# A change to a kernel

A Trainium2 kernel in raw Bass. Each change is traced through the code before it is run; then its result is given, and at the end why.

## The inputs

From the reference program:

~~~python
D_MODEL = 1024
BATCH = 1
SEQ = 1024
DEPTH = 1
CHUNK = 64
HEAD_DIM = 64
SB_HEADS = D_MODEL // 4 // HEAD_DIM
SB_WIDTH = SB_HEADS * HEAD_DIM
SB_BLOCK = 128
LRU_WIDTH = D_MODEL // 2
LRU_BLOCKS = 8
LRU_BLOCK_DIM = LRU_WIDTH // LRU_BLOCKS
LRU_C = 8.0
CONV_WIDTH = 4
SWA_HEADS = D_MODEL // 4 // HEAD_DIM
SWA_KV_HEADS = 2
SWA_GROUP = SWA_HEADS // SWA_KV_HEADS
SWA_WIDTH = SWA_HEADS * HEAD_DIM
SWA_KV_WIDTH = SWA_KV_HEADS * HEAD_DIM
WINDOW = 128
WINDOW_CHUNKS = WINDOW // CHUNK
REL_BUCKETS = 32
REL_MAX_DIST = 128
D_MIX = SB_WIDTH + LRU_WIDTH + SWA_WIDTH
D_IN = 3 * SB_WIDTH + 2 * LRU_WIDTH + SWA_WIDTH + 2 * SWA_KV_WIDTH
D_FF = 4 * D_MODEL
EPS = 1e-6
NEG_INF = -1e30
kernel_name = "hymba_style_sb_rglru_swa_encoder"
_drawn_inputs = setup_inputs
def setup_inputs(seed: int = 0) -> dict:
    key = jax.random.key(seed)
    ks = jax.random.split(key, 20)
    f32 = jnp.float32
    L = DEPTH
    def nrm(k, shape, scale):
        return jax.random.normal(k, shape, f32) * scale
    def gain(k, shape):
        return 1.0 + 0.05 * jax.random.normal(k, shape, f32)
    a0 = jax.random.uniform(ks[10], (L, LRU_WIDTH), f32, 0.9, 0.999)
    return {
        "x": jax.random.normal(ks[0], (BATCH, SEQ, D_MODEL), f32),
        "g_pre_mix": gain(ks[1], (L, D_MODEL)),
        "w_in": nrm(ks[2], (L, D_MODEL, D_IN), D_MODEL ** -0.5),
        "conv_w": nrm(ks[3], (L, CONV_WIDTH, LRU_WIDTH), CONV_WIDTH ** -0.5),
        "conv_b": nrm(ks[4], (L, LRU_WIDTH), 0.01),
        "lru_wa": nrm(ks[5], (L, LRU_BLOCKS, LRU_BLOCK_DIM, LRU_BLOCK_DIM), LRU_BLOCK_DIM ** -0.5),
        "lru_ba": nrm(ks[6], (L, LRU_WIDTH), 0.01),
        "lru_wx": nrm(ks[7], (L, LRU_BLOCKS, LRU_BLOCK_DIM, LRU_BLOCK_DIM), LRU_BLOCK_DIM ** -0.5),
        "lru_bx": nrm(ks[8], (L, LRU_WIDTH), 0.01),
        "lru_lambda": jnp.log(a0) - jnp.log1p(-a0),
        "swa_sinks": nrm(ks[9], (L, SWA_HEADS), 0.5),
        "rel_bias": nrm(ks[11], (REL_BUCKETS, SWA_HEADS), 0.5),
        "g_group": gain(ks[12], (L, D_MIX)),
        "w_out": nrm(ks[13], (L, D_MIX, D_MODEL), D_MIX ** -0.5),
        "g_post_mix": gain(ks[14], (L, D_MODEL)),
        "g_pre_mlp": gain(ks[15], (L, D_MODEL)),
        "w_ff_in": nrm(ks[16], (L, D_MODEL, D_FF), D_MODEL ** -0.5),
        "w_ff_out": nrm(ks[17], (L, D_FF, D_MODEL), D_FF ** -0.5),
        "g_post_mlp": gain(ks[18], (L, D_MODEL)),
    }
def setup_inputs(seed=0):
    import zlib
    import numpy as np
    out = dict(_drawn_inputs(seed))
    spreads = {}
    factors = {'lru_ba': 41.591, 'lru_bx': 29.392, 'swa_sinks': 200.0}
    for name, (base, spread) in spreads.items():
        noise = np.random.default_rng([zlib.crc32(name.encode()), seed]).standard_normal(out[name].shape)
        drawn = base * np.exp(spread * noise) if base else spread * noise
        out[name] = __import__('jax').numpy.asarray(drawn.astype(out[name].dtype))
    for name, factor in factors.items():
        out[name] = (out[name] * factor).astype(out[name].dtype)
    return out
~~~

## The kernel

This version passes the check below. Parts that the changes do not touch are left out, as marked.

~~~python
import math
from contextlib import ExitStack
import numpy as np
import concourse.bass as bass
from concourse import mybir
F32 = mybir.dt.float32
F32R = mybir.dt.float32r
U32 = mybir.dt.uint32
ALU = mybir.AluOpType
ACT = mybir.ActivationFunctionType
AX_X = mybir.AxisListType.X
P = 128
BANK = 512
S = 1024
D = 1024
HEAD = 64
CHUNK = 64
DFF = 4 * D
LRU_TILES = 4
# ... lines 20 to 24 left out
SCALE = 1.0 / math.sqrt(HEAD)
GELU_C = 2.0 * math.sqrt(2.0 / math.pi)
TOK = S // P
KD = D // P
HALVES = S // BANK
GRANULE = 256
IN_COLS = [768, 1024, 1280, 1536, 0, 256, 512, 1792, 2048]
N_IN = len(IN_COLS)
OUT_K = 4
N_OUT = 4
FF_STEP = 512
N_STEPS = DFF // FF_STEP
G0 = N_IN + N_OUT
# ... lines 38 to 47 left out
def encoder_layer(nc, x, g_pre_mix, w_in, conv_w, conv_b, lru_wa, lru_ba, lru_wx, lru_bx,
# ... lines 49 to 52 left out
    with ExitStack() as ctx:
        K = 1024
        base = (nc.sbuf_base + 31) // 32 * 32
        ACT_AT, W_AT, STAGE_AT, Y_AT, X_AT, WORK_AT, CONST_AT = (
# ... lines 57 to 59 left out
        def at(name, shape, offset, dt=F32):
            return nc.alloc_sbuf_tensor_at(name, shape, dt, offset=offset)
# ... lines 62 to 65 left out
        def sem(name):
            return ctx.enter_context(nc.semaphore(name))
        act_hi = at("act_hi", [P, KD, S], ACT_AT, F32R)
        act_lo = at("act_lo", [P, KD, S], ACT_AT + 32 * K, F32R)
        vtok = at("vtok", [P, TOK, 256], ACT_AT)
        cvtok = at("cvtok", [P, TOK, P], ACT_AT + 8 * K)
        cvshift = at("cvshift", [P, TOK, P], ACT_AT + 12 * K)
# ... lines 73 to 82 stand in the diff
        junk_tail = at("junk_tail", [P, D], ACT_AT + 32 * K)
        w_hi = at("w_hi", [P, 2, 2048], W_AT, F32R)
# ... lines 85 to 87 left out
        xr = at("xr", [P, 10, S], X_AT)
        f_hi = at("f_hi", [P, OUT_K, S], X_AT, F32R)
        f_lo = at("f_lo", [P, OUT_K, S], X_AT + 16 * K, F32R)
        relu = at("relu", [P, 2, S], X_AT + 32 * K)
        work = at("work", [P, 6, S], WORK_AT)
        f_sq = at("f_sq", [P, 2, S], WORK_AT)
        ident = const("ident", P)
# ... lines 95 to 97 left out
        g_pre_mix_c = const("g_pre_mix_c", KD)
        g_pre_mlp_c = const("g_pre_mlp_c", KD)
        g_group_c = const("g_group_c", KD)
# ... lines 101 to 116 left out
        rstd = const("rstd", 3 * TOK)
# ... lines 118 to 123 left out
        rel_row = work[0:4, 1, 0:REL_SPAN + 1]
        flip = work[0:CHUNK, 3, 0:P]
# ... lines 126 to 132 stand in the diff
        gate_w_zero, gate_w_loaded = sem("gate_w_zero"), sem("gate_w_loaded")
        rel_summed, rel_copied, rel_stored, rel_back = (
            sem("rel_summed"), sem("rel_copied"), sem("rel_stored"), sem("rel_back"))
        band_ready, band_copied = sem("band_ready"), sem("band_copied")
# ... lines 137 to 143 left out
        proj_ready, proj_copied = sem("proj_ready"), sem("proj_copied")
# ... lines 145 to 149 left out
        v_turned, v_copied, cv_shifted = sem("v_turned"), sem("v_copied"), sem("cv_shifted")
        win_scores, win_max, win_exp, win_probs = (
            sem("win_scores"), sem("win_max"), sem("win_exp"), sem("win_probs"))
        win_turned, win_pt, win_out, win_copied = (
# ... lines 154 to 161 stand in the diff
            sem("mix_hi"), sem("mix_lo"))
        y_ready, y_added = sem("y_ready"), sem("y_added")
        xb_loaded = [sem(f"xb_loaded{i}") for i in range(2)]
# ... lines 165 to 181 left out
        sv_t = [y[:, 4, :], y[:, 5, :]]
        cq_t = [y[:, 6, :], y[:, 7, :]]
        ck_t, cv_t = xr[:, 8, :], xr[:, 9, :]
        o_t = [work[:, 0, :], work[:, 1, :], *[xr[:, 4 + c, :] for c in range(LRU_TILES)],
               work[:, 2, :], work[:, 3, :]]
        def w_slot(t, slot, kind):
            v = t[:, slot, :]
            return (v.rearrange("p (k n) -> p k n", k=KD) if kind == "in"
# ... lines 190 to 195 stand in the diff
            return 4 * g + 3 + n
        def slot_free(eng, g, q=None, m=None):
# ... lines 198 to 208 left out
        SB = [(p, half, j, max(0, P * j - BANK * half))
              for p in range(2) for half in range(HALVES)
              for j in reversed(range(4 * (half + 1)))]
        def first_of_chain(s):
            return s == 0 or SB[s][:2] != SB[s - 1][:2]
        def last_of_chain(s):
            return s == len(SB) - 1 or SB[s][:2] != SB[s + 1][:2]
        def chain_of(s):
            return 2 * SB[s][0] + SB[s][1]
        def diagonal(s):
            return SB[s][2] * P >= SB[s][1] * BANK
        def masked(eng, s, raw, on_diagonal):
            if diagonal(s):
# ... lines 222 to 229 stand in the diff
                if not (isinstance(piece, int) and piece < 2):
                    sp.wait_ge(w_lo_ready, piece - 1)
                sp.dma_start(dst, src).then_inc(stage_loaded[slot], 16)
# ... lines 233 to 237 left out
            def load_out(g, w, rows, col):
                for s in range(2):
                    half_granule(stage[:, s, :].rearrange("p (k n) -> p k n", k=2),
                                 w[bass.ds(rows[s], 2 * P), col:col + BANK]
                                 .rearrange("(k p) n -> p k n", p=P), 2 * g + s, s)
# ... lines 243 to 247 left out
            for g in range(2, N_IN):
                load_in(g, w_in[0], IN_COLS[g])
                if g == 2:
                    sp.wait_ge(rel_copied, 1)
                    sp.dma_start(rel_dram, rel_row).then_inc(rel_stored, 16)
                    sp.wait_ge(rel_stored, 16)
                    sliding = bass.AP(rel_dram.tensor, 0, [[1, CHUNK], [REL_SPAN + 1, 4], [1, P]])
                    sp.dma_start(rel_slide, sliding).then_inc(rel_back, 16)
# ... lines 256 to 262 stand in the diff
            sp.wait_ge(mix_lo, KD)
# ... lines 264 to 270 stand in the diff
            load_in(G0 + 1, w_ff_in[0], GRANULE)
            for i in range(TOK):
                sp.wait_ge(h_ready, i + 1)
                sp.dma_start(h_dram[P * i:P * (i + 1), :], y[:, i, :]).then_inc(h_stored, 16)
# ... lines 275 to 287 left out
            sp.wait_ge(hid_ready, 8 * N_STEPS)
            sp.dma_start(h_back[:, :, :], h_dram.rearrange("(i p) d -> p i d", p=P))\
                .then_inc(h_loaded, 16)
            for i in range(TOK):
# ... lines 292 to 298 stand in the diff
            def after(ins):
                n[0] += 1
                ins.then_inc(pool_step, 1)
                pool.wait_ge(pool_step, n[0])
# ... lines 303 to 315 left out
            for c in range(LRU_TILES):
                g = xr[:, 4 + c, :]
                poly = work[:, 4, :]
                pool.wait_ge(proj_copied, tile_copied(2 + c // 2, c % 2))
                if c:
                    pool.wait_ge(gelu_used, c)
# ... lines 322 to 330 stand in the diff
                return nc.gpsimd.affine_select(out=t, in_=t, compare_op=ALU.is_gt, fill=0.0,
                                               base=0, pattern=[[0, 2], [1, P]],
                                               channel_multiplier=-1)
            def weights_mask(s):
                if diagonal(s):
                    b, c0 = s % 2, SB[s][3]
# ... lines 337 to 357 stand in the diff
                pool.wait_ge(y_scaled, i + 1)
# ... lines 359 to 367 left out
        def _(pe):
# ... lines 369 to 416 left out
            def token_major(slot, a_hi, a_lo, s, ks, bank, first=0, last=OUT_K - 1):
                whi, wlo = w_slot(w_hi, slot, "out"), w_slot(w_lo, slot, "out")
                for k in ks:
                    toks = slice(P * s, P * (s + 1))
                    mm = three_passes(ps[:, bank, :],
                                      (a_hi[:, k, toks], a_lo[:, k, toks]),
                                      (whi[:, k, :], wlo[:, k, :]), k == first, k == last)
                return mm
# ... lines 425 to 455 left out
            def group_sums(grp, bank, squares):
                tiles = GROUPS[grp]
                pe.wait_ge(grp_sq, sum(len(x) for x in GROUPS[:grp + 1]))
                for n in range(len(tiles)):
                    for i in range(TOK):
                        mm = nc.tensor.matmul(ps[:, bank, i:i + 1],
                                              squares[n][:, P * i:P * (i + 1)], ones[:, :],
# ... lines 463 to 487 stand in the diff
                    i, e = divmod(c, 2)
                    lo = max(0, CHUNK * (c - 1))
                    off = P - min(P, CHUNK * (c + 1) - lo)
                    mm = nc.tensor.matmul(
                        ps[CHUNK * e:CHUNK * (e + 1), b + i // 4,
                           P * (i % 4) + off:P * (i % 4 + 1)],
                        qt[rows, CHUNK * c:CHUNK * (c + 1)], ck_t[rows, lo:CHUNK * (c + 1)],
                        start=True, stop=True)
# ... lines 496 to 501 stand in the diff
                    mm = nc.tensor.transpose(ps[:, 4 + i // 4, P * (i % 4):P * (i % 4 + 1)],
                                             swa_p[:, h % 2, i, :], ident[:, :])
                mm.then_inc(win_turned, 1)
            def window_out(h):
# ... lines 506 to 511 left out
                for c in range(2 * TOK):
                    i, e = divmod(c, 2)
                    v = cvtok if e else cvshift
                    mm = nc.tensor.matmul(
                        ps[HEAD * (h % 2):HEAD * (h % 2 + 1), 6 + i // 4,
                           P * (i % 4) + CHUNK * e:P * (i % 4) + CHUNK * (e + 1)],
                        v[:, i, HEAD * kv:HEAD * (kv + 1)],
# ... lines 519 to 528 stand in the diff
                if s < 2:
# ... lines 530 to 532 left out
                for a in range(2):
                    rows = slice(HEAD * a, HEAD * (a + 1))
                    mm = nc.tensor.matmul(ps[:, 2 * (s % 2) + a, c0:],
                                          sk_t[p][rows, P * j:P * (j + 1)],
                                          sq_t[p][rows, BANK * half + c0:BANK * (half + 1)],
# ... lines 538 to 606 stand in the diff
                    if first and a == 0:
# ... lines 608 to 638 left out
        def _(act):
            n_step = [0]
            def after(ins):
                n_step[0] += 1
                ins.then_inc(act_step, 1)
                act.wait_ge(act_step, n_step[0])
            def split_hi(g, slot, q=None, m=None):
                slot_free(act, g, q, m)
                for s in range(2):
                    act.wait_ge(stage_loaded[s], 16 * (g + 1))
                    nc.scalar.copy(w_hi[:, slot, 1024 * s:1024 * (s + 1)], stage[:, s, :])\
                        .then_inc(w_hi_ready, 1)
# ... lines 651 to 672 left out
            def group_rsqrt(grp):
                cols = slice(TOK * grp, TOK * (grp + 1))
                act.wait_ge(grp_var, grp + 1)
                after(nc.scalar.activation(ln_var[:, cols], var[:, cols], ACT.Ln))
                nc.scalar.activation(rs0[:, cols], ln_var[:, cols], ACT.Exp, scale=-0.5)\
                    .then_inc(grp_rs0, 1)
            def round_inputs(first, half, gain):
                for k in range(KD):
                    t = first + KD * half + k
                    act.wait_ge(xt_ready, t + 1)
# ... lines 683 to 693 stand in the diff
                                 (lam_c, lru_lambda)):
                    act.dma_start(dst[:, :], src[0].rearrange("(c p) -> p c", p=P))\
                        .then_inc(consts_loaded, 16)
# ... lines 697 to 702 left out
            for m, w in enumerate((lru_wa, lru_wx)):
                for blk in range(2 * LRU_TILES):
                    r = HEAD * (blk % 2)
# ... lines 706 to 712 stand in the diff
            for i in range(4):
# ... lines 714 to 762 left out
            act.wait_ge(v_turned, 1)
            nc.scalar.preload_act_table_set("natural_log_exp_and_others")
            for b in range(4):
# ... lines 766 to 773 stand in the diff
                nc.scalar.activation(swa_p[:, b], swa_p[:, b], ACT.Exp).then_inc(win_exp, 1)
# ... lines 775 to 782 stand in the diff
                nc.scalar.copy(swa_pt[:, h % 2].rearrange("p i k -> p (i k)"),
                               ps[:, 4:6, :].rearrange("p b n -> p (b n)")).then_inc(win_pt, 1)
                if h % 2:
# ... lines 786 to 798 stand in the diff
                                     ps[:, 2 * (s % 2):2 * (s % 2) + 2, c0:], ACT.Exp)\
                    .then_inc(w_raw, 1)
# ... lines 801 to 808 stand in the diff
                act.wait_ge(z_abs, s + 1)
                after(nc.scalar.activation(e, e, ACT.Exp))
                nc.scalar.activation(e, e, ACT.Ln, bias=1.0).then_inc(sp_ln, 1)
                if s:
# ... lines 813 to 834 stand in the diff
            for j in range(4):
                act.wait_ge(y_added, banks_out(3) + 4 * (j + 1))
# ... lines 837 to 874 left out
        def _(dve):
            n_step = [0]
            def after(ins):
                n_step[0] += 1
                ins.then_inc(dve_step, 1)
                dve.wait_ge(dve_step, n_step[0])
            def split_lo(g, slot):
                for s in range(2):
                    dve.wait_ge(w_hi_ready, 2 * g + s + 1)
                    cols = slice(1024 * s, 1024 * (s + 1))
                    nc.vector.tensor_tensor(w_lo[:, slot, cols], stage[:, s, :],
                                            w_hi[:, slot, cols].bitcast(F32), ALU.subtract)\
                        .then_inc(w_lo_ready, 1)
# ... lines 888 to 899 left out
            def group_variance(grp, bank):
                cols = slice(TOK * grp, TOK * (grp + 1))
                dve.wait_ge(grp_sum, grp + 1)
                nc.vector.tensor_scalar(var[:, cols], ps[:, bank, 0:TOK],
                                        1.0 / (P * len(GROUPS[grp])), EPS, ALU.mult, ALU.add)\
                    .then_inc(grp_var, 1)
            def group_rsqrt(grp):
                dve.wait_ge(grp_rs0, grp + 1)
                after(newton(slice(TOK * grp, TOK * (grp + 1))))
            def rest_inputs(first, half, gain):
                for k in range(KD):
                    t = first + KD * half + k
                    dve.wait_ge(u_hi_ready, t + 1)
                    toks = slice(BANK * half, BANK * (half + 1))
                    nc.vector.scalar_tensor_tensor(
# ... lines 915 to 926 stand in the diff
            after(nc.vector.tensor_scalar(neg_decay_c[:, :], decay_c[:, :], -LRU_C, None, ALU.mult))
            nc.vector.tensor_scalar(decay_c[:, :], decay_c[:, :], LRU_C, None,
                                    ALU.mult).then_inc(lam_done, 1)
# ... lines 930 to 932 left out
            def convolution(c):
# ... lines 934 to 943 left out
                for lag in range(1, CONV_WIDTH):
                    after(ins)
                    ins = nc.vector.scalar_tensor_tensor(
# ... lines 947 to 969 left out
            def copy_scaled(g, half, n):
# ... lines 971 to 980 left out
                for dst, rows in parts:
                    ins = nc.vector.scalar_tensor_tensor(out=dst, in0=src[rows, :], scalar=scale,
# ... lines 983 to 985 left out
            for g in range(N_IN):
# ... lines 987 to 994 left out
                if 2 <= g < 2 + LRU_TILES:
# ... lines 996 to 1008 stand in the diff
                m = m_row[:, TOK * b:TOK * (b + 1)]
# ... lines 1010 to 1028 left out
            def window_norm(h):
# ... lines 1030 to 1033 left out
                after(nc.vector.tensor_reduce(d, s, AX_X, ALU.add))
                after(nc.vector.tensor_tensor(d, d, sink_e[:, TOK * b:TOK * (b + 1)], ALU.add))
# ... lines 1036 to 1081 stand in the diff
                                               in1=row_g, op0=ALU.mult, op1=ALU.mult)\
                    .then_inc(inc, 1)
            def norm_pair(j, ready, inc):
# ... lines 1085 to 1117 stand in the diff
            rest_inputs(2 * KD, 1, g_pre_mlp_c)
            dve.wait_ge(rs_row_ready, 2)
# ... lines 1120 to 1186 left out
~~~

## The check

Each version is built for the chip and then run in the instruction-level simulator with its race detector on. The run must end, and the outputs must be finite and agree with the reference within bounds. A version can fail by a data race, a semaphore race, a deadlock, NaN or inf, wrong values, a read of memory that it has not written, or a refusal by the build. The simulator fills memory that was never written with NaN and refuses most reads of bytes that still belong to an earlier tile.

## Change 1, to the kernel above

~~~diff
--- before.py
+++ after.py
@@ -73,10 +73,14 @@
         sb_e = at("sb_e", [P, 2, 2, BANK], ACT_AT + 16 * K)
         sb_l = at("sb_l", [P, 2, 2, BANK], ACT_AT + 24 * K)
         sb_w = at("sb_w", [P, 2, 2, BANK], ACT_AT + 32 * K)
-        neg_tri = at("neg_tri", [P, P], ACT_AT + 60 * K)
-        neg_ones = at("neg_ones", [P, P], ACT_AT + 61 * K)
+        neg_raw = at("neg_raw", [P, 2, P], ACT_AT + 8 * K)
+        neg_tri = at("neg_tri", [P, P], ACT_AT + 9 * K, F32R)
+        neg_ones = at("neg_ones", [P, P], ACT_AT + 9 * K + 512, F32R)
         x_again = at("x_again", [P, 4, D], ACT_AT + 16 * K)
-        sb_later = at("sb_later", [P, 2, BANK], ACT_AT + 40 * K)
+        sb_carry = at("sb_carry", [P, 2, BANK], ACT_AT + 12 * K)
+        sb_hi = at("sb_hi", [P, 2, 2, BANK], ACT_AT + 40 * K, F32R)
+        sb_lo = at("sb_lo", [P, 2, 2, BANK], ACT_AT + 24 * K, F32R)
+        y_early = at("y_early", [P, 4, D], ACT_AT + 48 * K)
         swa_p = at("swa_p", [P, 2, TOK, P], ACT_AT + 44 * K)
         swa_pt = at("swa_pt", [P, 2, TOK, P], ACT_AT + 52 * K)
         h_back = at("h_back", [P, TOK, D], ACT_AT)
@@ -126,7 +130,7 @@
         rel_slide = work[0:CHUNK, 2, 0:4 * P].rearrange("p (h k) -> p h k", h=4)
         ps = ctx.enter_context(nc.psum_tensor("ps", [P, 8, BANK], F32))
         x_loaded = [sem(f"x_loaded{i}") for i in range(2)]
-        consts_loaded = sem("consts_loaded")
+        gain_loaded, consts_loaded = sem("gain_loaded"), sem("consts_loaded")
         stage_loaded = [sem(f"stage_loaded{i}") for i in range(2)]
         w_hi_ready, w_lo_ready = sem("w_hi_ready"), sem("w_lo_ready")
         tables_ready, flip_ready = sem("tables_ready"), sem("flip_ready")
@@ -154,8 +158,11 @@
             sem("win_turned"), sem("win_pt"), sem("win_out"), sem("win_copied"))
         z_ready, z_abs, sp_ln, log_raw, log_masked = (
             sem("z_ready"), sem("z_abs"), sem("sp_ln"), sem("log_raw"), sem("log_masked"))
-        expo_ready, later_ready, w_raw, w_masked, pv_done, o_copied = (
-            sem("expo_ready"), sem("later_ready"), sem("w_raw"), sem("w_masked"),
+        log_hi, log_lo, carry_ready, carry_copied, carry_added, neg_ready = (
+            sem("log_hi"), sem("log_lo"), sem("carry_ready"), sem("carry_copied"),
+            sem("carry_added"), sem("neg_ready"))
+        expo_ready, w_raw, w_masked, pv_done, o_copied = (
+            sem("expo_ready"), sem("w_raw"), sem("w_masked"),
             sem("pv_done"), sem("o_copied"))
         grp_sq, grp_sum, grp_var, grp_rs0, mix_hi, mix_lo = (
             sem("grp_sq"), sem("grp_sum"), sem("grp_var"), sem("grp_rs0"),
@@ -190,6 +197,11 @@
                     else v.rearrange("p (k n) -> p k n", k=OUT_K))
         GROUPS = ((2, 3, 4, 5), (6, 7), (0, 1))
         Y0 = 6 * TOK
+        N_EARLY = 9
+        def bank_out(n):
+            return 5 if n < N_EARLY else 4 + n % 4
+        def early(s):
+            return max(0, N_EARLY * (s - 2) // (len(SB) - 2))
         def banks_out(n):
             return TOK * (n if n <= 2 else 2 * n - 2)
         def tile_copied(g, n):
@@ -222,8 +234,11 @@
                 eng.wait_ge(on_diagonal, sum(diagonal(r) for r in range(s + 1)))
             else:
                 eng.wait_ge(raw, s + 1)
-        def summed(s):
+        def carries(s):
             return sum(not last_of_chain(r) for r in range(s + 1))
+        def adds(s):
+            return sum(not first_of_chain(r) for r in range(s + 1))
+        SPLIT_STEP = next((s for s in range(len(SB)) if early(s) >= TOK), len(SB))
         @block.sync
         def _(sp):
             def half_granule(dst, src, piece, slot):
@@ -256,7 +271,8 @@
             for n in range(2):
                 load_out(N_IN + n, w_out[0], (2 * P, 4 * P), 512 * n)
             load_out(N_IN + 2, w_out[0], (6 * P, 0), 0)
-            sp.wait_ge(y_ready, 1)
+            load_out(N_IN + 3, w_out[0], (6 * P, 0), 512)
+            sp.wait_ge(expo_ready, len(SB))
             for i in range(4):
                 sp.dma_start(x_again[:, i, :], x[0, P * i:P * (i + 1), :])\
                     .then_inc(xb_loaded[0], 16)
@@ -264,7 +280,6 @@
             for i in range(4):
                 sp.dma_start(work[:, i, :], x[0, P * (i + 4):P * (i + 5), :])\
                     .then_inc(xb_loaded[1], 16)
-            load_out(N_IN + 3, w_out[0], (6 * P, 0), 512)
             sp.wait_ge(grp_var, 3)
             sp.dma_start(work[:, 4, :], g_post_mix.partition_broadcast(P)).then_inc(rows_loaded, 16)
             load_in(G0, w_ff_in[0], 0)
@@ -292,7 +307,7 @@
                 sp.wait_ge(out_ready, i + 1)
                 sp.dma_start(out[0, P * i:P * (i + 1), :], y[:, i, :]).then_inc(out_stored, 16)
             sp.wait_ge(out_stored, 16 * TOK)
-        N_CONST_LOADS = 11
+        N_CONST_LOADS = 10
         @block.gpsimd
         def _(pool):
             n = [0]
@@ -322,9 +337,9 @@
                 after(nc.gpsimd.tensor_tensor(poly, g, g, ALU.mult))
                 after(nc.gpsimd.tensor_scalar(poly, poly, 0.044715, 1.0, ALU.mult, ALU.add))
                 nc.gpsimd.tensor_tensor(poly, poly, g, ALU.mult).then_inc(gelu_poly, 1)
-            pool.wait_ge(v_turned, 2)
-            after(nc.gpsimd.memset(neg_ones[:, :], -1.0))
-            nc.gpsimd.affine_select(out=neg_tri[:, :], in_=neg_ones[:, :], compare_op=ALU.is_ge,
+            pool.wait_ge(win_out, 4)
+            after(nc.gpsimd.memset(neg_raw[:, 1, :], -1.0))
+            nc.gpsimd.affine_select(out=neg_raw[:, 0, :], in_=neg_raw[:, 1, :], compare_op=ALU.is_ge,
                                     fill=0.0, base=0, pattern=[[-1, P]],
                                     channel_multiplier=1).then_inc(tables_ready, 1)
             def keep_before(t):
@@ -337,21 +352,11 @@
                     pool.wait_ge(w_raw, s + 1)
                     keep_before(sb_w[:, b, :, c0:c0 + P]).then_inc(w_masked, 1)
             for s, (p, half, j, c0) in enumerate(SB):
-                b = s % 2
-                if first_of_chain(s):
-                    if s:
-                        pool.wait_ge(expo_ready, s)
-                    after(nc.gpsimd.memset(sb_later[:, :, :], 0.0))
                 if diagonal(s):
                     pool.wait_ge(log_raw, s + 1)
-                    keep_before(sb_l[:, b, :, c0:c0 + P]).then_inc(log_masked, 1)
+                    keep_before(sb_l[:, s % 2, :, c0:c0 + P]).then_inc(log_masked, 1)
                 if s:
                     weights_mask(s - 1)
-                if not last_of_chain(s):
-                    masked(pool, s, log_raw, log_masked)
-                    pool.wait_ge(expo_ready, s + 1)
-                    nc.gpsimd.tensor_tensor(sb_later[:, :, c0:], sb_later[:, :, c0:],
-                                            sb_l[:, b, :, c0:], ALU.add).then_inc(later_ready, 1)
             weights_mask(len(SB) - 1)
             for i in range(TOK):
                 pool.wait_ge(xb_loaded[i // 4], 64)
@@ -463,25 +468,25 @@
                                               start=n == 0 and i == 0, stop=n == len(tiles) - 1,
                                               skip_group_check=True)
                 mm.then_inc(grp_sum, 1)
-            pe.wait_ge(proj_copied, 4 * N_IN)
-            group_sums(0, 2, [xr[:, c, :] for c in range(4)])
-            for i in range(TOK):
-                for a in range(2):
-                    mm = nc.tensor.transpose(ps[:, 4 + i // 2, 256 * (i % 2) + P * a:
-                                                256 * (i % 2) + P * (a + 1)],
-                                             sv_t[a][:, P * i:P * (i + 1)], ident[:, :])
-            mm.then_inc(v_turned, 1)
-            for i in range(TOK):
-                mm = nc.tensor.transpose(ps[:, i // 4, P * (i % 4):P * (i % 4 + 1)],
-                                         cv_t[:, P * i:P * (i + 1)], ident[:, :])
-            mm.then_inc(v_turned, 1)
+            def turn_v():
+                for i in range(TOK):
+                    for a in range(2):
+                        mm = nc.tensor.transpose(ps[:, 4 + i // 2, 256 * (i % 2) + P * a:
+                                                    256 * (i % 2) + P * (a + 1)],
+                                                 sv_t[a][:, P * i:P * (i + 1)], ident[:, :])
+                mm.then_inc(v_turned, 1)
+                for i in range(TOK):
+                    mm = nc.tensor.transpose(ps[:, 2 + i // 4, P * (i % 4):P * (i % 4 + 1)],
+                                             cv_t[:, P * i:P * (i + 1)], ident[:, :])
+                mm.then_inc(v_turned, 1)
             def window_scores(h):
                 kv, qt = h // 2, cq_t[h % 2]
                 rows = slice(HEAD * kv, HEAD * (kv + 1))
                 b = 2 * (h % 2)
-                pe.wait_ge(v_copied, 6)
+                if h == 0:
+                    pe.wait_ge(proj_copied, 4 * N_IN)
                 if h == 1:
-                    pe.wait_ge(grp_var, 1)
+                    pe.wait_ge(v_copied, 6)
                 if h >= 2:
                     pe.wait_ge(win_max, h - 1)
                 for c in range(2 * TOK):
@@ -496,6 +501,8 @@
                 mm.then_inc(win_scores, 1)
             def window_turn(h):
                 pe.wait_ge(win_probs, h + 1)
+                if h == 0:
+                    pe.wait_ge(grp_var, 1)
                 if h >= 1:
                     pe.wait_ge(win_pt, h)
                 for i in range(TOK):
@@ -519,10 +526,13 @@
                         swa_pt[:, h % 2, i, CHUNK * e:CHUNK * (e + 1)], start=True, stop=True)
                 mm.then_inc(win_out, 1)
             window_scores(0)
+            turn_v()
+            window_scores(1)
+            group_sums(0, 4, [xr[:, c, :] for c in range(4)])
             for h in range(4):
-                if h < 3:
-                    window_scores(h + 1)
                 window_turn(h)
+                if h < 2:
+                    window_scores(h + 2)
                 window_out(h)
             def scores(s):
                 p, half, j, c0 = SB[s]
@@ -538,69 +548,90 @@
                                           start=True, stop=False, skip_group_check=True)
                 mm.then_inc(z_ready, 1)
             def exponents(s):
-                p, half, j, c0 = SB[s]
-                masked(pe, s, log_raw, log_masked)
-                if not first_of_chain(s):
-                    pe.wait_ge(later_ready, summed(s - 1))
+                c0 = SB[s][3]
+                pe.wait_ge(log_lo, s + 1)
                 for a in range(2):
-                    bank = ps[:, 2 * (s % 2) + a, :]
-                    first = first_of_chain(s)
-                    mm = nc.tensor.matmul(bank[:, c0:], neg_tri[:, :], sb_l[:, s % 2, a, c0:],
-                                          start=False, stop=first, skip_group_check=True)
-                    if not first:
-                        c1 = SB[s - 1][3]
-                        mm = nc.tensor.matmul(bank[:, c1:], neg_ones[:, :], sb_later[:, a, c1:],
-                                              start=False, stop=True, skip_group_check=True)
+                    for part in (sb_hi, sb_lo):
+                        mm = nc.tensor.matmul(ps[:, 2 * (s % 2) + a, c0:], neg_tri[:, :],
+                                              part[:, s % 2, a, c0:], start=False,
+                                              stop=part is sb_lo, skip_group_check=True)
                 mm.then_inc(expo_ready, 1)
+            def carry(s):
+                c0 = SB[s][3]
+                if adds(s):
+                    pe.wait_ge(carry_copied, adds(s))
+                elif s == 0:
+                    pe.wait_ge(win_copied, 2)
+                for a in range(2):
+                    for part in (sb_hi, sb_lo):
+                        mm = nc.tensor.matmul(ps[:, 6 + a, c0:], neg_ones[:, :],
+                                              part[:, s % 2, a, c0:],
+                                              start=first_of_chain(s) and part is sb_hi,
+                                              stop=part is sb_lo, skip_group_check=True)
+                mm.then_inc(carry_ready, 1)
             def weighted(s):
                 p, half, j, c0 = SB[s]
                 masked(pe, s, w_raw, w_masked)
                 if first_of_chain(s):
-                    if chain_of(s) >= 2:
-                        pe.wait_ge(o_copied, chain_of(s) - 1)
+                    if chain_of(s):
+                        pe.wait_ge(o_copied, chain_of(s))
                     else:
                         pe.wait_ge(win_pt, 4)
                 for a in range(2):
                     mm = nc.tensor.matmul(
-                        ps[HEAD * a:HEAD * (a + 1), 4 + chain_of(s) % 2, c0:],
+                        ps[HEAD * a:HEAD * (a + 1), 4, c0:],
                         vtok[:, j, P * p + HEAD * a:P * p + HEAD * (a + 1)],
                         sb_w[:, s % 2, a, c0:], start=first_of_chain(s),
                         stop=last_of_chain(s), skip_group_check=True)
                 mm.then_inc(pv_done, 1)
+            def recurrent_out(n):
+                g, s = divmod(n, TOK)
+                if s == 0:
+                    pe.wait_ge(w_lo_ready, 2 * (N_IN + g + 1))
+                if n == 0:
+                    pe.wait_ge(mix_lo, 4)
+                    pe.wait_ge(grp_var, 2)
+                elif n < N_EARLY:
+                    pe.wait_ge(y_added, n)
+                elif n < N_EARLY + 4:
+                    if n == N_EARLY:
+                        pe.wait_ge(y_added, N_EARLY)
+                        pe.wait_ge(carry_copied, adds(len(SB) - 1))
+                    if bank_out(n) == 4:
+                        pe.wait_ge(o_copied, 4)
+                else:
+                    pe.wait_ge(y_added, n - 3)
+                token_major((N_IN + g) % 2, f_hi, f_lo, s, range(OUT_K), bank_out(n))\
+                    .then_inc(y_ready, 1)
             scores(0)
-            pe.wait_ge(tables_ready, 2)
+            pe.wait_ge(neg_ready, 2)
             for s in range(len(SB)):
                 if s + 1 < len(SB):
                     scores(s + 1)
+                if s and not last_of_chain(s - 1):
+                    carry(s - 1)
                 exponents(s)
                 if s:
                     weighted(s - 1)
                 if s == 1:
-                    pe.wait_ge(win_copied, 2)
-                    group_sums(1, 6, [work[:, 4, :], work[:, 5, :]])
+                    group_sums(1, 5, [work[:, 4, :], work[:, 5, :]])
+                for n in range(early(s), early(s + 1)):
+                    recurrent_out(n)
             weighted(len(SB) - 1)
-            for g in range(N_OUT):
+            for n in range(N_EARLY, 2 * TOK):
+                recurrent_out(n)
+            group_sums(2, 0, [work[:, 4, :], work[:, 5, :]])
+            for g in range(2, N_OUT):
                 slot = (N_IN + g) % 2
                 pe.wait_ge(w_lo_ready, 2 * (N_IN + g + 1))
-                pe.wait_ge(mix_lo, 4 * (g // 2 + 1))
+                pe.wait_ge(mix_lo, KD)
                 for s in range(TOK):
-                    n = banks_out(g) + (s if g < 2 else 2 * s)
-                    if n == 0:
-                        pe.wait_ge(grp_var, 2)
-                        pe.wait_ge(o_copied, 4)
-                    elif n >= 4:
-                        pe.wait_ge(y_added, n - 3)
-                    if g < 2:
-                        token_major(slot, f_hi, f_lo, s, range(OUT_K), 4 + n % 4)\
+                    n = banks_out(g) + 2 * s
+                    for part in range(2):
+                        pe.wait_ge(y_added, n + part - 3)
+                        token_major(slot, act_hi, act_lo, s, (2 * part, 2 * part + 1),
+                                    bank_out(n + part), first=2 * part, last=2 * part + 1)\
                             .then_inc(y_ready, 1)
-                        continue
-                    token_major(slot, act_hi, act_lo, s, (0, 1), 4 + n % 4, last=1)\
-                        .then_inc(y_ready, 1)
-                    pe.wait_ge(y_added, n - 2)
-                    token_major(slot, act_hi, act_lo, s, (2, 3), 4 + (n + 1) % 4, first=2)\
-                        .then_inc(y_ready, 1)
-                if g == 0:
-                    group_sums(2, 0, [work[:, 4, :], work[:, 5, :]])
             def mlp_step(q, first):
                 for a in range(2):
                     g = G0 + 4 * q + a
@@ -683,11 +714,13 @@
                     nc.scalar.activation(act_hi[:, k, BANK * half:BANK * (half + 1)],
                                          ps[:, 4 + t % 4, :], ACT.Copy, scale=gain[:, k:k + 1])\
                         .then_inc(u_hi_ready, 1)
+            with nc.allow_non_contiguous_dma(reason="one element a partition"):
+                act.dma_start(g_pre_mix_c[:, :], g_pre_mix[0].rearrange("(k p) -> p k", p=P))\
+                    .then_inc(gain_loaded, 16)
             act.dma_start(onehot_c, onehot).then_inc(consts_loaded, 16)
             act.dma_start(rel_c[0:REL_BUCKETS, :], rel_bias).then_inc(consts_loaded, 16)
             with nc.allow_non_contiguous_dma(reason="small vectors of one element a partition"):
-                for dst, src in ((g_pre_mix_c, g_pre_mix), (g_pre_mlp_c, g_pre_mlp),
-                                 (g_group_c, g_group)):
+                for dst, src in ((g_pre_mlp_c, g_pre_mlp), (g_group_c, g_group)):
                     act.dma_start(dst[:, :], src[0].rearrange("(k p) -> p k", p=P))\
                         .then_inc(consts_loaded, 16)
                 for dst, src in ((conv_b_c, conv_b), (ba_c, lru_ba), (bx_c, lru_bx),
@@ -706,7 +739,7 @@
                     act.dma_start(gate_w[r:r + HEAD, m, blk // 2, r:r + HEAD], w[0, blk])\
                         .then_inc(gate_w_loaded, 16)
             nc.scalar.preload_act_table_set("natural_log_exp_and_others")
-            act.wait_ge(consts_loaded, 16 * N_CONST_LOADS)
+            act.wait_ge(gain_loaded, 16)
             round_inputs(0, 0, g_pre_mix_c)
             split_hi(0, 0)
             act.wait_ge(eps_ready, 1)
@@ -766,8 +799,7 @@
                 nc.scalar.copy(vtok[:, 2 * b:2 * b + 2, :], ps[:, 4 + b, :]).then_inc(v_copied, 1)
             act.wait_ge(v_turned, 2)
             for b in range(2):
-                nc.scalar.copy(cvtok[:, 4 * b:4 * b + 4, :], ps[:, b, :]).then_inc(v_copied, 1)
-            group_rsqrt(0)
+                nc.scalar.copy(cvtok[:, 4 * b:4 * b + 4, :], ps[:, 2 + b, :]).then_inc(v_copied, 1)
             def window_exp(h):
                 b = h % 2
                 act.wait_ge(win_max, h + 1)
@@ -775,8 +807,10 @@
                 nc.scalar.activation(sink_e[:, TOK * b:TOK * (b + 1)],
                                      m_row[:, TOK * b:TOK * (b + 1)], ACT.Exp, scale=-1.0,
                                      bias=sink_c[:, h:h + 1]).then_inc(win_exp, 1)
+            window_exp(0)
+            window_exp(1)
+            group_rsqrt(0)
             for h in range(4):
-                window_exp(h)
                 act.wait_ge(win_turned, h + 1)
                 if h >= 2:
                     act.wait_ge(win_out, h - 1)
@@ -786,13 +820,20 @@
                     act.wait_ge(win_out, h + 1)
                     nc.scalar.copy(o_t[6 + h // 2], ps[:, 6:8, :].rearrange("p b n -> p (b n)"))\
                         .then_inc(win_copied, 1)
+                if h < 2:
+                    window_exp(h + 2)
+                nc.scalar.activation(f_hi[:, h, :], o_t[2 + h], ACT.Copy,
+                                     scale=g_group_c[:, 2 + h:3 + h]).then_inc(mix_hi, 1)
             act.wait_ge(win_copied, 2)
             for n in range(2):
                 nc.scalar.activation(work[:, 4 + n, :], o_t[6 + n], ACT.Square)\
                     .then_inc(grp_sq, 1)
             def weights_exp(s):
                 c0 = SB[s][3]
-                act.wait_ge(expo_ready, s + 1)
+                if first_of_chain(s):
+                    act.wait_ge(expo_ready, s + 1)
+                else:
+                    act.wait_ge(carry_added, adds(s))
                 if s >= 2:
                     act.wait_ge(pv_done, s - 1)
                 nc.scalar.activation(sb_w[:, s % 2, :, c0:],
@@ -801,8 +842,16 @@
             def output_copy(s):
                 p, half = SB[s][:2]
                 act.wait_ge(pv_done, s + 1)
-                nc.scalar.copy(o_t[p][:, BANK * half:BANK * (half + 1)],
-                               ps[:, 4 + chain_of(s) % 2, :]).then_inc(o_copied, 1)
+                nc.scalar.copy(o_t[p][:, BANK * half:BANK * (half + 1)], ps[:, 4, :])\
+                    .then_inc(o_copied, 1)
+            def round_log(s):
+                c0 = SB[s][3]
+                masked(act, s, log_raw, log_masked)
+                nc.scalar.copy(sb_hi[:, s % 2, :, c0:], sb_l[:, s % 2, :, c0:])\
+                    .then_inc(log_hi, 1)
+            act.wait_ge(tables_ready, 2)
+            for t, dst in enumerate((neg_tri, neg_ones)):
+                nc.scalar.copy(dst[:, :], neg_raw[:, t, :]).then_inc(neg_ready, 1)
             for s in range(len(SB)):
                 c0 = SB[s][3]
                 e = sb_e[:, s % 2, :, c0:]
@@ -813,22 +862,27 @@
                     weights_exp(s - 1)
                 if s >= 2 and last_of_chain(s - 2):
                     output_copy(s - 2)
+                round_log(s)
+                if not first_of_chain(s):
+                    c1 = SB[s - 1][3]
+                    act.wait_ge(carry_ready, carries(s - 1))
+                    if adds(s) > 1:
+                        act.wait_ge(carry_added, adds(s) - 1)
+                    nc.scalar.copy(sb_carry[:, :, c1:], ps[:, 6:8, c1:]).then_inc(carry_copied, 1)
                 if s == 4:
                     group_rsqrt(1)
-                if s % 2 and s // 2 in range(1, 1 + LRU_TILES):
-                    k = s // 2 - 1
-                    nc.scalar.activation(f_hi[:, k, :], o_t[2 + k], ACT.Copy,
-                                         scale=g_group_c[:, 2 + k:3 + k]).then_inc(mix_hi, 1)
+                if s == SPLIT_STEP:
+                    split_hi(N_IN + 2, N_IN % 2)
             weights_exp(len(SB) - 1)
             output_copy(len(SB) - 1)
-            act.wait_ge(grp_var, 2)
             act.wait_ge(o_copied, 4)
-            for n in range(2):
-                nc.scalar.activation(work[:, 4 + n, :], o_t[n], ACT.Square).then_inc(grp_sq, 1)
             for n, k in enumerate((6, 7, 0, 1)):
                 nc.scalar.activation(act_hi[:, n, :], o_t[k], ACT.Copy,
                                      scale=g_group_c[:, k:k + 1]).then_inc(mix_hi, 1)
-            split_hi(N_IN + 2, N_IN % 2)
+            for n in range(2):
+                nc.scalar.activation(work[:, 4 + n, :], o_t[n], ACT.Square).then_inc(grp_sq, 1)
+            if SPLIT_STEP == len(SB):
+                split_hi(N_IN + 2, N_IN % 2)
             group_rsqrt(2)
             split_hi(N_IN + 3, (N_IN + 1) % 2)
             split_hi(G0, G0 % 2)
@@ -915,12 +969,13 @@
                         out=act_lo[:, k, toks], in0=ps[:, 4 + t % 4, :], scalar=gain[:, k:k + 1],
                         in1=act_hi[:, k, toks].bitcast(F32), op0=ALU.mult, op1=ALU.subtract)\
                         .then_inc(u_lo_ready, 1)
+            dve.wait_ge(gain_loaded, 16)
+            rest_inputs(0, 0, g_pre_mix_c)
+            split_lo(0, 0)
             dve.wait_ge(consts_loaded, 16 * N_CONST_LOADS)
             nc.vector.tensor_scalar(lam_t[:, :].bitcast(U32), lam_c[:, :].bitcast(U32), SIGN, None,
                                     ALU.bitwise_or).then_inc(lam_abs, 1)
             after(nc.vector.tensor_scalar(decay_c[:, :], lam_c[:, :], -1.0, 0.0, ALU.mult, ALU.max))
-            rest_inputs(0, 0, g_pre_mix_c)
-            split_lo(0, 0)
             rsqrt(slice(0, TOK), 1)
             dve.wait_ge(lam_ln, 1)
             after(nc.vector.tensor_tensor(decay_c[:, :], decay_c[:, :], lam_t[:, :], ALU.add))
@@ -996,13 +1051,13 @@
                     convolution(g - 2)
                 copy_scaled(g, 1, 1)
                 split_lo(g + 2, g % 2)
-            group_variance(0, 2)
-            dve.wait_ge(v_copied, 6)
-            nc.vector.memset(cvshift[0:CHUNK, 0, :], 0.0).then_inc(cv_shifted, 1)
-            nc.vector.tensor_copy(cvshift[0:CHUNK, 1:TOK, :], cvtok[CHUNK:P, 0:TOK - 1, :])\
-                .then_inc(cv_shifted, 1)
-            nc.vector.tensor_copy(cvshift[CHUNK:P, :, :], cvtok[0:CHUNK, :, :])\
-                .then_inc(cv_shifted, 1)
+            def shift_v():
+                dve.wait_ge(v_copied, 6)
+                nc.vector.memset(cvshift[0:CHUNK, 0, :], 0.0).then_inc(cv_shifted, 1)
+                nc.vector.tensor_copy(cvshift[0:CHUNK, 1:TOK, :], cvtok[CHUNK:P, 0:TOK - 1, :])\
+                    .then_inc(cv_shifted, 1)
+                nc.vector.tensor_copy(cvshift[CHUNK:P, :, :], cvtok[0:CHUNK, :, :])\
+                    .then_inc(cv_shifted, 1)
             def window_max(h):
                 b = h % 2
                 s = swa_p[:, b]
@@ -1036,46 +1091,77 @@
                 after(nc.vector.reciprocal(d, d))
                 nc.vector.tensor_tensor(s, s, d.unsqueeze(2).to_broadcast([P, TOK, P]),
                                         ALU.mult).then_inc(win_probs, 1)
+            def rest_group(n, k, hi, lo, at_k):
+                dve.wait_ge(mix_hi, n + 1)
+                nc.vector.scalar_tensor_tensor(
+                    out=lo[:, at_k, :], in0=o_t[k], scalar=g_group_c[:, k:k + 1],
+                    in1=hi[:, at_k, :].bitcast(F32), op0=ALU.mult, op1=ALU.subtract)\
+                    .then_inc(mix_lo, 1)
+            window_max(0)
+            shift_v()
+            window_max(1)
+            group_variance(0, 4)
             for h in range(4):
-                window_max(h)
                 window_norm(h)
+                if h == 0:
+                    group_rsqrt(0)
+                if h < 2:
+                    window_max(h + 2)
+                rest_group(h, h + 2, f_hi, f_lo, h)
             def minus_abs(s):
                 c0 = SB[s][3]
                 dve.wait_ge(z_ready, s + 1)
                 nc.vector.tensor_scalar(sb_e[:, s % 2, :, c0:].bitcast(U32),
                                         ps[:, 2 * (s % 2):2 * (s % 2) + 2, c0:].bitcast(U32),
                                         SIGN, None, ALU.bitwise_or).then_inc(z_abs, 1)
-            def rest_group(n, k, hi, lo, at_k):
-                dve.wait_ge(mix_hi, n + 1)
-                nc.vector.scalar_tensor_tensor(
-                    out=lo[:, at_k, :], in0=o_t[k], scalar=g_group_c[:, k:k + 1],
-                    in1=hi[:, at_k, :].bitcast(F32), op0=ALU.mult, op1=ALU.subtract)\
-                    .then_inc(mix_lo, 1)
+            def recurrent_row(n):
+                g, s = divmod(n, TOK)
+                dve.wait_ge(y_ready, n + 1)
+                dst = (y_early if s < 4 else y)[:, s, BANK * g:BANK * (g + 1)]
+                nc.vector.tensor_scalar(dst, ps[:, bank_out(n), :], rstd[:, s:s + 1], None,
+                                        ALU.mult).then_inc(y_added, 1)
             minus_abs(0)
             for s in range(len(SB)):
                 c0 = SB[s][3]
                 dve.wait_ge(sp_ln, s + 1)
                 if s >= 2:
-                    dve.wait_ge(later_ready, summed(s - 2))
+                    dve.wait_ge(carry_ready, carries(s - 2))
                     dve.wait_ge(expo_ready, s - 1)
                 nc.vector.scalar_tensor_tensor(
                     out=sb_l[:, s % 2, :, c0:], in0=ps[:, 2 * (s % 2):2 * (s % 2) + 2, c0:],
                     scalar=0.0, in1=sb_e[:, s % 2, :, c0:], op0=ALU.max, op1=ALU.add)\
                     .then_inc(log_raw, 1)
                 if s + 1 < len(SB):
-                    if s >= 1:
-                        dve.wait_ge(log_raw, s)
+                    dve.wait_ge(log_raw, s + 1)
                     minus_abs(s + 1)
+                dve.wait_ge(log_hi, s + 1)
+                nc.vector.tensor_tensor(sb_lo[:, s % 2, :, c0:], sb_l[:, s % 2, :, c0:],
+                                        sb_hi[:, s % 2, :, c0:].bitcast(F32), ALU.subtract)\
+                    .then_inc(log_lo, 1)
+                if s:
+                    for n in range(early(s - 1), early(s)):
+                        recurrent_row(n)
+                if not first_of_chain(s):
+                    c1 = SB[s - 1][3]
+                    dve.wait_ge(expo_ready, s + 1)
+                    dve.wait_ge(carry_copied, adds(s))
+                    z = ps[:, 2 * (s % 2):2 * (s % 2) + 2, c1:]
+                    nc.vector.tensor_tensor(z, z, sb_carry[:, :, c1:], ALU.add)\
+                        .then_inc(carry_added, 1)
                 if s == 1:
-                    group_rsqrt(0)
-                if s == 3:
-                    group_variance(1, 6)
+                    group_variance(1, 5)
                 if s == 5:
                     group_rsqrt(1)
-                if s % 2 and s // 2 in range(1, 1 + LRU_TILES):
-                    rest_group(s // 2 - 1, s // 2 + 1, f_hi, f_lo, s // 2 - 1)
-            for n, k in enumerate((6, 7, 0, 1)):
-                rest_group(4 + n, k, act_hi, act_lo, n)
+                if s == SPLIT_STEP:
+                    split_lo(N_IN + 2, N_IN % 2)
+            for i, n in enumerate(range(early(len(SB) - 1), 2 * TOK)):
+                recurrent_row(n)
+                if i < 4:
+                    rest_group(4 + i, (6, 7, 0, 1)[i], act_hi, act_lo, i)
+            if SPLIT_STEP == len(SB):
+                split_lo(N_IN + 2, N_IN % 2)
+            group_variance(2, 0)
+            group_rsqrt(2)
             def scaled_row(i, row_g, inc):
                 row = y[:, i, :]
                 nc.vector.scalar_tensor_tensor(out=row, in0=row, scalar=rstd[:, i:i + 1],
@@ -1085,33 +1171,27 @@
                 rsqrt(slice(2 * j, 2 * j + 2), ready)
                 for i in (2 * j, 2 * j + 1):
                     scaled_row(i, work[:, 4, :], inc)
-            for g in range(N_OUT):
+            for g in range(2, N_OUT):
                 cols = slice(BANK * (g % 2), BANK * (g % 2 + 1))
                 for s in range(TOK):
-                    for grp in ((0,) if g < 2 else (1, 2)):
-                        n = banks_out(g) + (s if g < 2 else 2 * s + grp - 1)
+                    for grp in (1, 2):
+                        n = banks_out(g) + 2 * s + grp - 1
                         dve.wait_ge(y_ready, n + 1)
-                        r = rstd[:, TOK * grp + s:TOK * grp + s + 1]
-                        if grp == 0:
-                            nc.vector.tensor_scalar(y[:, s, cols], ps[:, 4 + n % 4, :], r, None,
-                                                    ALU.mult).then_inc(y_added, 1)
-                        else:
-                            if grp == 2:
-                                dve.wait_ge(y_added, n)
-                            nc.vector.scalar_tensor_tensor(
-                                out=y[:, s, cols], in0=ps[:, 4 + n % 4, :], scalar=r,
-                                in1=y[:, s, cols], op0=ALU.mult, op1=ALU.add)\
-                                .then_inc(y_added, 1)
+                        if grp == 2 or s >= 4:
+                            dve.wait_ge(y_added, n)
+                        nc.vector.scalar_tensor_tensor(
+                            out=y[:, s, cols], in0=ps[:, bank_out(n), :],
+                            scalar=rstd[:, TOK * grp + s:TOK * grp + s + 1],
+                            in1=(y_early if grp == 1 and s < 4 else y)[:, s, cols],
+                            op0=ALU.mult, op1=ALU.add).then_inc(y_added, 1)
                     if g == 3 and s % 2 and s > 1:
                         if s == 3:
                             dve.wait_ge(rows_loaded, 16)
                         norm_pair(s // 2 - 1, s // 2 + 1, y_scaled)
                 if g < N_OUT - 1:
-                    split_lo(N_IN + g + 2, (N_IN + g) % 2)
-                if g == 0:
-                    group_variance(2, 0)
-                if g == 1:
-                    group_rsqrt(2)
+                    split_lo(N_IN + g + 1, (N_IN + g + 1) % 2)
+                else:
+                    split_lo(G0, G0 % 2)
             norm_pair(3, 5, y_scaled)
             rest_inputs(2 * KD, 0, g_pre_mlp_c)
             rsqrt(slice(0, TOK), 6)
~~~

### Trace

1. Diff in order.
 - Buffers: `neg_raw` ACT+8K to 9K, `neg_tri` and `neg_ones` (F32R) 9K to 10K, `sb_carry` 12K to 16K, `sb_hi` 40K to 48K, `sb_lo` 24K to 32K (the bytes of `sb_l`), `y_early` 48K to 64K. `sb_later` goes.
 - Semaphores: `gain_loaded`, `log_hi`, `log_lo`, `carry_ready`, `carry_copied`, `carry_added`, `neg_ready`.
 - Helpers: `bank_out`, `early`, `carries`, `adds`, `SPLIT_STEP`.
 - Sync: `load_out(N_IN + 3)` moves up; `x_again` waits for `expo_ready`. Constant count 11 to 10.
 - Pool: constants go to `neg_raw` after `win_out` 4; the running sum is removed.
 - PE: the window phase is reordered, carry sums go to banks 6 and 7, early output rows to bank 5.
 - ACT: rounding, carry copies, earlier `f_hi`, and the last squares now after the `mix_hi` copies.
 - DVE: `sb_lo`, carry add, early rows, split moves.

2. Loop sizes. `SB` has 2 x (4 + 8) = 24 steps. `early(s)` = 9(s-2)//22 for s >= 2: early(4)=0, early(5)=1, early(21)=7, early(22)=8, early(23)=8, early(24)=9. Thus `SPLIT_STEP` is 22.

3. Do the window reorderings wait in a ring? PE runs scores(0) in banks 0 and 1, turns v in 4 to 7 and cv in 2 and 3, then scores(1) in 2 and 3 after `v_copied` 6, then group sums in bank 4. ACT copies the six banks, then `window_exp(0)`. DVE runs `window_max(0)`, `shift_v`, `window_max(1)`, `group_variance(0, 4)`. `window_turn(0)` waits `grp_var` 1 before reusing bank 4. At h=0 DVE needs `mix_hi` 1 only after `window_max(2)`, and ACT gives it after `window_exp(2)`, which needs `win_max` 3. The chain advances.

4. Can `f_hi[:, h, :]` overwrite `xr[:, h, :]` while group 0 sums read it? ACT passes `group_rsqrt(0)`, which waits `grp_var` 1, first. `f_lo` slot h is the same bytes as `o_t[2 + h]`, so that subtraction is in place, after `mix_hi`.

5. Constants. `neg_raw` lies on `cvtok`; `pool.wait_ge(win_out, 4)` puts it behind the last window matmul. ACT rounds it after `tables_ready` 2 and PE waits `neg_ready` 2. The new gain wait covers `g_pre_mix_c` on both engines that read it, and DVE still waits for the remaining 10 loads.

6. Is `sb_hi` overwritten early? Slot s%2 at step s was read by exponents(s-2) and carry(s-2). DVE waits `carry_ready` carries(s-2) and `expo_ready` s-1 before `log_raw`, and ACT's `masked` wait follows that. `sb_lo` is written over `sb_l` only after `log_hi`. Slot 1 lies on `swa_p[:, 0]`, whose last transposes precede `win_copied` 2, which ACT waits on.

7. Carry, first trips. s=0: no add. s=1: PE issues carry(0) with c0 = 384, waiting `win_copied` 2; ACT waits `carry_ready` 1 and copies columns 384 on; DVE waits `expo_ready` 2 and `carry_copied` 1 and adds. The sum has one PSUM input and one SBUF input, within the VectorE rule. s=2: carry(1) waits `carry_copied` 1. Later, wider columns find clear bits after the chain's single `start`, so they overwrite. The Trainium skill's PSUM page states this behaviour. At s=4 a new chain starts; adds(4)=3 copies are awaited before banks 6 and 7 are cleared. Last step 23: weights wait `carry_added` adds(23), which DVE supplies.

8. Early rows. PE issues n=0 at the end of s=4, after `grp_var` 2 and `mix_lo` 4; DVE reads it at s=5. n=7 is issued at s=21, so the printed order lets the step-22 split proceed; `slot_free` is left out. n=8 is issued at s=23 and read after the loop. n=9 to 12 take banks 5, 6, 7, 4, with the carry copies and `o_copied` 4 awaited. n=13 waits `y_added` 10, which released bank 5. `y_early` overlays swa buffers that PE finished reading before its `y_ready` increments. No ring appears.

9. `x_again` at 16K to 32K: sync waits `expo_ready` 24, which follows the last `log_lo`. carry(22) precedes exponents(23), so `sb_e`, `sb_l` and `sb_lo` have no later reader. This load closes.

10. Next sync wait: `sp.wait_ge(mix_lo, KD)`, with KD = 8, then `sp.dma_start(work[:, i, :], x[...])` for i = 0 to 3. Who still reads `work` rows 0 to 3? `o_t` is `work[:, 0]`, `work[:, 1]`, four `xr` rows, `work[:, 2]`, `work[:, 3]`. The readers at the tail are the `mix_hi` copies, `rest_group`, and ACT's squares of `o_t[0]` and `o_t[1]`.

11. Old ACT order at the tail: the two squares first, then four copies with `mix_hi`. ACT is a strict FIFO per the skill's PSUM page, and the squares lay ahead of the increments that led to `mix_lo` 8. New order: `act_hi` copies for k = 6, 7, 0, 1 bring `mix_hi` to 8, and only then `nc.scalar.activation(work[:, 4 + n, :], o_t[n], ACT.Square).then_inc(grp_sq, 1)` for n = 0, 1.

12. Does anything else hold `mix_lo` 8 behind the squares? DVE after the loop starts at early(23)=8: row 8, rest_group(4); row 9, rest_group(5); row 10, rest_group(6); row 11, rest_group(7). The last waits `mix_hi` 8 and `y_ready` 12. PE issues rows 9 to 15 before `group_sums(2, 0, ...)`, and that call is the only place that waits for the last squares through `grp_sq`. So `y_ready` 12 does not carry them. `mix_lo` reaches 8 with the squares possibly unfinished.

13. Could the sync queue itself carry the order? `load_out(N_IN + 3)` used to follow these DMAs and now precedes them. `sp.wait_ge(grp_var, 3)`, which does imply the squares have been read, comes only after the `work` loads. Between `mix_lo` and the loads no other wait stands. ACT's reads of `work[:, 0]` and `work[:, 1]` and the DMA writes to those same 4 KiB rows are therefore unordered.

14. Remaining places. `act_hi` slots 0 to 3 follow `o_copied` 4, hence all uses of `vtok` and `neg_*`; `act_lo` slots 0 to 3 follow `mix_hi` 5. Work rows 4 and 5 were released by `grp_var` 2 inside `group_rsqrt(1)` at s=4, so the removed wait there is covered. Group 2 adds read `y_early` for s < 4, otherwise `y` with a `y_added` wait.

15. Weighing: the printed waits form no ring, and the values follow the intended arithmetic. The square moved behind `mix_hi` loses its only ordering before the reload of `work` rows 0 and 1. In practice DMA latency may let the reads finish first, but a detector that goes by ordering should report it on any schedule. The forecast is a data race between ACT's square of `o_t[0]` or `o_t[1]` and the x reload.

Verdict before the run: it fails with a data race (chance of passing: 6 in 100).

### Result

The version failed with a data race.

~~~text
RaceCondition: Single-core race (core 0)
WRITE(work_77) without proper synchronization with prior op READ(work_77) which is Activation instruction #267, but this WRITE is only synchronized with Activation instructions through #266. The current op is SDMA packets on HWDGE queue of SP (qSPDynamicHW) engines 0,1,2,3,4,5,6,7,8,9,10,11,12,13,14,15 (#40 on engine 0).
Prior Instruction I-4141 : ACT Activation out=[dt.float32@work_77_set+4096:[[6144, 128], [1, 1024]]] in=[dt.float32@work_77_set:[[6144, 128], [1, 1024]], 0, 1, 0] func=ActivationFunctionType.Square  update:S[grp_sq]++1
Current Instruction I-177 :  SP DMACopy wait:S[mix_lo]>=8 out=[dt.float32@work_77_set:[[6144, 128], [1, 1024]]] in=[dt.float32@in_x_set+524288:[[1024, 128], [1, 1024]]] queue=qSPDynamicHW mode=Copy oob_is_err=True cce_op=AluOpType.bypass single_packet=False ant_dge_precooked=True  update:S[xb_loaded1]+=16
~~~

## Trying a fix

Steps 10 to 13 found this fault: Activation #267 is a Square reading row 0 of `work_77`, the current SP DMA rewrites that row, and `mix_lo` 8 reaches only #266. Sync must also wait for `grp_sq` 8, the total over `GROUPS`; `mix_lo` still guards DVE's reads.

~~~diff
--- before.py
+++ after.py
@@ -278,4 +278,5 @@
                     .then_inc(xb_loaded[0], 16)
             sp.wait_ge(mix_lo, KD)
+            sp.wait_ge(grp_sq, sum(len(tiles) for tiles in GROUPS))
             for i in range(4):
                 sp.dma_start(work[:, i, :], x[0, P * (i + 4):P * (i + 5), :])\
~~~

The count 4 + 2 + 2 = 8 includes both late squares, so rows 0 and 1 are reloaded only after their reads. Those squares follow the `mix_hi` copies and need nothing that sync sends later, so no ring appears. The load of `work[:, 4, :]` already follows `grp_var` 3. The remaining risk is a second fault in the norm tail that the race hid, or a different total in a left-out line; both look modest. Chance of passing: 85 in 100.

The patched version passed the check.

The pass confirms that waiting for all squares removes the reported race, and the patch cures the fault; it was not run on a chip. The first four of the eight squares stand in left-out lines, so that count rests on the printed `grp_sq` wait in `group_sums`. Rows 2 and 3, which `mix_lo` 8 already covered, now wait for the squares too, so the patch gives up that overlap.

## Why change 1 failed

The rule is in the code and the message: the DMA needs a wait that follows every reader of the row. Before the change the squares stood ahead of the `mix_hi` copies in ACT's in-order queue, so `mix_lo` 8 covered them.

On a chip nothing orders ACT's read against the DMA either. If the new x lands first, the square and the group's variance are wrong; whether timing allows that is not run.

The trace in hindsight. The forecast was right. Steps 11 to 13 decided it. The message names row 0 alone; the square of row 1 was left open by the same order, and the same wait closes it.

One sentence of step 14 is false: the adds that read `y_early` for s < 4 are those with `grp == 1`, while the `grp == 2` adds always read `y` after a `y_added` wait; the forecast does not rest on it. The early-row numbers (`SPLIT_STEP` 22, banks 5, 6, 7, 4 for n = 9 to 12) recount correctly. The patched version's pass agrees with the trace on the carry, the overlaid buffers and the bank reuse in the simulator. Step 8 left `slot_free` unread, as it said.

To carry over. When instructions on one engine are reordered around a semaphore increment, list what later waits had covered by queue order, both those on that semaphore and those on a semaphore raised after a wait on it, as `mix_lo` is raised after `mix_hi`. Here a read that moved behind the increment lost its protection from a DMA that reuses the buffer.
